# Adaptive-norm attention block: sliding-window and forget-gated heads, gated output projection

A Trainium2 kernel in Tile, and a series of changes to it. Each change is traced through the code, then its result is given.

The kernel normalises `x` into fp16 high and low halves in `hT` and runs projection units from `punits` between the steps of two attention phases, first sliding-window heads and then forget-gated heads. TensorE multiplies the split operands into PSUM banks handed out by `bank()`, ScalarE and VectorE evacuate them, and DMAs park attention outputs in `o_d` and gates in `z_d`. Work that must follow a matmul by some distance is queued with `after(n, f)` and issued by the n-th later `tick()`; the forget-gated loop has two ticks per step and 20 steps per head. During head 7 the output stage starts: `Out.load` brings one row tile of `o_d` and `z_d` on chip, `Out.turn` transposes and gates it into `self.hl`, and `Out.product` multiplies it with the split output weights in `ounits` order. Slots of the pools and the dependencies between instructions in written order keep the buffers apart.

## The inputs

The reference program's inputs, by name, type and shape:

~~~text
x: float32 [1, 2048, 1024]
c: float32 [1, 1024]
positions: int32 [1, 2048]
w_ada: float32 [1, 1024, 3072]
b_ada: float32 [1, 3072]
g_pre: float32 [1, 1024]
w_in: float32 [1, 1024, 3336]
b_fgate: float32 [1, 8]
sinks: float32 [1, 8]
w_out: float32 [1, 1024, 1024]
g_post: float32 [1, 1024]
~~~

## The kernel

This version passes the check below. Parts that the changes do not touch are left out, as marked.

~~~python
import math
from contextlib import ExitStack
import concourse.bass as bass
import concourse.tile as tile
from concourse import mybir
from concourse.bass_isa import ReduceOp
from concourse.masks import make_identity
from concourse._compat import with_exitstack
F32 = mybir.dt.float32
F32R = mybir.dt.float32r
F16 = mybir.dt.float16
BF16 = mybir.dt.bfloat16
I32 = mybir.dt.int32
AF = mybir.ActivationFunctionType
ALU = mybir.AluOpType
AX = mybir.AxisListType
P = 128
S = 2048
D = 1024
KT = D // P
NB = S // P
CH = 512
NCH = S // CH
HALF = 1024
EPS = 1e-6
PS_SCALE = 2.0 ** -25
NEG = -1.0e30
VB = P + 8
LIFT = 10.0 * math.log(2.0)
LIFT_A = 3.0 * math.log(2.0)
XA, XB, XC = 2.0 ** 15, 2.0 ** 6, 2.0 ** -5
XM, XR, VW = 66, 69, 129
TWO_PI = 2.0 * math.pi
OFF_QA, OFF_KA, OFF_VA, OFF_FA, OFF_ZA = 0, 512, 1024, 1536, 1544
OFF_QB, OFF_KB, OFF_VB, OFF_ZB = 2056, 2568, 2696, 2824
# ... lines 36 to 52 left out
):
    nc = tc.nc
    V, A, G, PE, SP = nc.vector, nc.scalar, nc.gpsimd, nc.tensor, nc.sync
    xs, os_ = x[0], out[0]
    w_ada0, w_in0, w_out0 = w_ada[0], w_in[0], w_out[0]
    DRAM = bass.MemoryType.DRAM
    PSUM = bass.MemoryType.PSUM
    dram = ctx.enter_context(tc.tile_pool(name="dram", bufs=1, space=DRAM))
    bkx = ExitStack()
    ps_bk = bkx.enter_context(tc.tile_pool(name="ps_bk", bufs=1, space=PSUM, reuse_waits="tile"))
    psx = ExitStack()
    ps_x = psx.enter_context(tc.tile_pool(name="ps_x", bufs=5, space=PSUM, reuse_waits="tile"))
    const = ctx.enter_context(tc.tile_pool(name="const", bufs=1))
    small = ctx.enter_context(tc.tile_pool(name="small", bufs=4))
    o_d = [dram.tile([CH, D], F32, name=f"o_d{t}") for t in range(NCH)]
    z_d = dram.tile([KT, P, S], F32, name="z_d")
    cs_d = dram.tile([32, S], F32, name="cs_d")
    sn_d = dram.tile([2, 32, S], F32, name="sn_d")
    mx_d = [dram.tile([P, 1], F32, name=f"mx_d{n}") for n in range(3)]
    def sm(n, tag):
        return small.tile([P, n], F32, tag=tag, name=tag)
    def pow2_floor(dst, src, bits_tag):
        t = sm(1, bits_tag)
        V.tensor_scalar(t[:], src, 1.0e-30, None, op0=ALU.max)
        V.tensor_scalar(dst.bitcast(I32), t[:].bitcast(I32), 0x7F800000, None, op0=ALU.bitwise_and)
    def rsqrt_mean(dst, ss, n):
# ... lines 79 to 81 left out
        h = small.tile([P, n], I32, tag="rs_h", name="rs_h")
        V.tensor_scalar(h[:], v[:].bitcast(I32), 1, None, op0=ALU.logical_shift_right)
        V.tensor_scalar(y[:].bitcast(I32), h[:], -1, 0x5F3759DF, op0=ALU.mult, op1=ALU.add)
        for it in range(3):
# ... lines 86 to 88 left out
            V.tensor_scalar(t[:], t[:], -0.5, 1.5, op0=ALU.mult, op1=ALU.add)
            y2 = dst if it == 2 else sm(n, "rs_y")
            V.tensor_tensor(y2[:], y[:], t[:], op=ALU.mult)
            y = y2
    right = ExitStack()
    hpx = ExitStack()
    hpool = hpx.enter_context(tc.tile_pool(name="hpool", bufs=1))
    wpool = right.enter_context(tc.tile_pool(name="wpool", bufs=2, side="right"))
    wpq = right.enter_context(tc.tile_pool(name="wpq", bufs=1, side="right"))
    mxp = right.enter_context(tc.tile_pool(name="mxp", bufs=3, side="right"))
    early = ExitStack()
    def early_pool(name, bufs):
        return early.enter_context(tc.tile_pool(name=name, bufs=bufs, side="right", reuse_waits="tile"))
    xin, hst, vbw = early_pool("xin", 5), early_pool("hst", 3), early_pool("vbw", 1)
    swx = ExitStack()
    swc = swx.enter_context(tc.tile_pool(name="swc", bufs=1))
    hT = [hpool.tile([P, 2, KT, CH], F16, name=f"hT{i}") for i in range(NCH)]
    cosT = swc.tile([P, S], F32, name="cosT")
    sinT = swc.tile([P, S], F32, name="sinT")
    pH = const.tile([P, 1], F32, name="pH")
    Gp = const.tile([P, KT], F32, name="Gp")
    Shp = const.tile([P, KT], F32, name="Shp")
    ident = const.tile([P, P], F32, name="ident")
    identb = const.tile([P, P], BF16, name="identb")
    identh = const.tile([P, P], F16, name="identh")
    dmaskT = const.tile([P, P], BF16, name="dmaskT")
    lift = const.tile([P, 1], F32, name="lift")
    pfl = const.tile([P, 1], F32, name="pfl")
    csum = const.tile([P, 8, NB], F32, name="csum")
    dmask = const.tile([P, P], BF16, name="dmask")
    triu = const.tile([P, P], F32, name="triu")
    ones = const.tile([P, P], F32, name="ones")
    sil = const.tile([P, KT], F32, name="sil")
    kf = const.tile([P, 1], F32, name="kf")
    bmask = const.tile([P, 2 * P], F32, name="bmask")
    bfg = const.tile([P, 8], F32, name="bfg")
    snk = const.tile([P, 8], F32, name="snk")
    def kappa(pw, name):
        kap = const.tile([P, 1], F32, name=f"kap_{name}")
        V.tensor_scalar(kap[:], pw[:], pH[:], 0.125, op0=ALU.mult, op1=ALU.mult)
        return kap
    bk = [ps_bk.tile([P, CH], F32, name=f"bk{n}") for n in range(3)]
    held, order_ = set(), [0, 1, 2]
    def bank(hold=False):
        n = next(n for n in order_ if n not in held)
        order_.remove(n)
        order_.append(n)
        if hold:
            held.add(n)
        return n
    def release(n):
        held.discard(n)
        order_.remove(n)
        order_.append(n)
    late = []
    def after(n, f):
        late.append([n, f])
    def tick():
        now = [f for n, f in late if n <= 1]
        late[:] = [[n - 1, f] for n, f in late if n > 1]
        for f in now:
            f()
    wq = {}
    kaps_seen = []
    def w_load(key, pieces):
        width = VB if key == "vb" else P
        raw = (vbw if key == "vb" else wpool).tile([P, KT, width], F32, tag="wraw", name=f"wr_{key}")
        o = 0
        for col0, n in pieces:
            G.dma_start(raw[:, :, o:o + n], w_in0[:, col0:col0 + n].rearrange("(k p) n -> p k n", p=P))
            o += n
        wq[key] = [raw]
    def w_max(key):
        mx = sm(1, "w_mx")
        V.tensor_reduce(mx[:], wq[key][0][:], axis=AX.XY, op=ALU.max, apply_absolute_value=True)
        md = mx_d[len(kaps_seen) % 3]
        kaps_seen.append(key)
        G.dma_start(md[:], mx[:])
        wq[key].append(md)
    def w_back(key):
        mxr = mxp.tile([P, P], F32, tag="mxr", name="mxr")
        G.dma_start(mxr[:], wq[key].pop().rearrange("p o -> (p o)").partition_broadcast(P))
        wq[key].append(mxr)
    def w_split(key, floor):
        raw, mxr = wq[key]
        mx2 = sm(1, "w_mx2")
        V.tensor_reduce(mx2[:], mxr[:], axis=AX.X, op=ALU.max)
        pw = sm(1, "w_pw")
        pow2_floor(pw[:], mx2[:], "w_p2")
        if floor:
            V.tensor_tensor(pw[:], pw[:], pfl[:], op=ALU.max)
        sw = sm(1, "w_sw")
        V.reciprocal(sw[:], pw[:])
        V.tensor_scalar(sw[:], sw[:], 2.0 ** 14, None, op0=ALU.mult)
        width = VB if key == "vb" else P
        pool = vbw if key == "vb" else wpq if key[0] in "qk" else wpool
        whl = pool.tile([P, 2, KT, width], F16, tag="whl", name=f"wh_{key}")
        A.activation(whl[:, 0], raw[:], AF.Identity, scale=sw[:])
        V.scalar_tensor_tensor(whl[:, 1], raw[:], sw[:], whl[:, 0], op0=ALU.mult, op1=ALU.subtract)
        wq[key] = whl
        return pw
    scl, isc, czs, facs, kaps = {}, {}, {}, {}, {}
    def col(name):
        return const.tile([P, 1], F32, name=name)
    def w_done(key):
        kind, j = key[:2], key[2:]
        pw = w_split(key, kind == "qk")
        if kind == "qk":
            kap = kappa(pw, key)
            scl[key] = col(f"scl_{key}")
            V.tensor_scalar(scl[key][:], kap[:], kap[:], 0.125, op0=ALU.mult, op1=ALU.mult)
            isc[key] = col(f"isc_{key}")
            V.reciprocal(isc[key][:], scl[key][:])
        elif kind == "qb":
            kap = kappa(pw, key)
            scl[key] = col(f"scl_{key}")
            V.tensor_scalar(scl[key][:], kap[:], kaps["kb"][:], 0.125, op0=ALU.mult, op1=ALU.mult)
        elif kind in ("va", "kb", "vb"):
            kaps[key] = kappa(pw, key)
            if kind == "vb":
                V.tensor_scalar(kf[:], kaps[key][:], PS_SCALE, None, op0=ALU.mult)
        else:
            czs[key] = col(f"cz_{key}")
            V.tensor_scalar(czs[key][:], pw[:], pH[:], 2.0 ** -29, op0=ALU.mult, op1=ALU.mult)
            facs[key] = col(f"fac_{key}")
            V.tensor_tensor(facs[key][:], kaps["vb" if kind == "zb" else f"va{j}"][:], czs[key][:], op=ALU.mult)
    def pieces(key):
        kind, j = key[:2], int(key[2:] or 0)
        if kind == "vb":
            return [(OFF_VB, P), (OFF_FA, 8)]
        if kind == "qk":
            return [(OFF_QA + j * 64, 64), (OFF_KA + j * 64, 64)]
        return [({"qb": OFF_QB, "kb": OFF_KB, "va": OFF_VA, "za": OFF_ZA, "zb": OFF_ZB}[kind] + j * P, P)]
    def proj_units(key, ci, evac):
        st_ = {}
        def unit(k):
            if k == 0:
                st_[0] = bank(True)
            whl, ps = wq[key], bk[st_[0]][:]
            for n, (a, b) in enumerate(((0, 0), (0, 1), (1, 0))):
                PE.matmul(ps, whl[:, a, k, :], hT[ci][:, b, k, :],
                          start=(k == 0 and n == 0), stop=(k == KT - 1 and n == 2))
            if k == KT - 1:
                evac(ps, lambda: release(st_[0]))
        return [lambda k=k: unit(k) for k in range(KT)]
    def value_units(key, ci, dst):
        st_ = {}
        def unit(n_):
            if n_ == 0:
                st_[0] = bank(True)
# ... lines 239 to 248 left out
                def low():
                    for h in range(2):
                        V.scalar_tensor_tensor(lo[:, :, h], pv4[:, :, h], PS_SCALE, hi[:, :, h],
                                               op0=ALU.mult, op1=ALU.subtract)
                    release(st_[0])
                after(2, low)
        return [lambda n=n: unit(n) for n in range(8)]
    def evac_z(kt, key, ci):
        def evac(ps, free):
            t = op_.tile([P, CH], F32, tag="tz", name="tz")
            def mul():
                V.scalar_tensor_tensor(t[:], t[:], 1.0, ps, op0=ALU.add, op1=ALU.mult)
                free()
                G.dma_start(z_d[kt, :, ci * CH:(ci + 1) * CH], t[:])
            after(1, lambda: A.activation(t[:], ps, AF.Tanh, scale=czs[key][:]))
            after(2, mul)
        return evac
    xt, rstd = {}, {}
    def load_x(t):
        xt[t] = xin.tile([P, D], F32, tag="xt", name=f"xt{t}")
        SP.dma_start(xt[t][:], xs[t * P:(t + 1) * P, :])
    def squares(ci):
        rstd[ci] = sm(4, "ss"), sm(4, "rst")
        for u in range(4):
            junk = hst.tile([P, D], BF16, tag="junk", name="junk", bufs=1)
            A.activation(junk[:], xt[ci * 4 + u][:], AF.Square, accum_out=rstd[ci][0][:, u:u + 1])
    def normal(ci):
        ss, rst = rstd.pop(ci)
        rsqrt_mean(rst, ss[:], 4)
        for u in range(4):
            t = ci * 4 + u
            V.tensor_scalar(xt[t][:], xt[t][:], rst[:, u:u + 1], None, op0=ALU.mult)
    def turn_x(ci, k):
        px = ps_x.tile([P, CH], F32, tag="x", name="px")
        for u in range(4):
            PE.transpose(px[:, u * P:(u + 1) * P], xt[ci * 4 + u][:, k * P:(k + 1) * P], ident[:])
        hf = hst.tile([P, CH], F32, tag="hf", name="hf")
        def split():
            V.tensor_copy(hT[ci][:, 0, k, :], hf[:])
            V.tensor_tensor(hT[ci][:, 1, k, :], hf[:], hT[ci][:, 0, k, :], op=ALU.subtract)
# ... lines 289 to 291 left out
    st = start.enter_context(tc.tile_pool(name="start", bufs=1, reuse_waits="tile"))
    wad = start.enter_context(tc.tile_pool(name="wad", bufs=8, reuse_waits="tile"))
    with tc.manual_schedule():
        rows = st.tile([P, P], F32, name="rows")
        posi = st.tile([P, CH], I32, name="posi")
        ifr = st.tile([P, 1], F32, name="ifr")
# ... lines 298 to 304 left out
        def load_ada(half, k):
            wa[half, k] = wad.tile([P, D], F32, tag="wa", name=f"wa{half}{k}")
            SP.dma_start(wa[half, k][:], w_ada0[k * P:(k + 1) * P, half * D:(half + 1) * D])
# ... lines 308 to 322 left out
        cols = st.tile([P, 40], F32, name="cols")
        V.tensor_copy(cols[:], bk[0][:, :40])
        th = st.tile([P, KT], F32, name="th")
        A.activation(th[:], cols[:, 0:8], AF.Tanh, scale=0.5)
        hc = st.tile([P, KT], F32, name="hc")
# ... lines 328 to 338 left out
        zero = st.tile([P, 2 * P], F32, name="zero")
        V.memset(zero[:], 0.0)
        bm1 = st.tile([P, 2 * P], F32, name="bm1")
        G.affine_select(bm1[:], zero[:], [[-1, 2 * P]], ALU.is_ge, NEG, base=P, channel_multiplier=1)
        G.affine_select(bmask[:], bm1[:], [[1, 2 * P]], ALU.is_ge, NEG, base=-1, channel_multiplier=-1)
        dm32 = st.tile([P, P], F32, name="dm32")
        G.affine_select(dm32[:], zero[:, :P], [[-1, P]], ALU.is_ge, NEG, base=0, channel_multiplier=1)
        dm32t = st.tile([P, P], F32, name="dm32t")
        G.affine_select(dm32t[:], zero[:, :P], [[1, P]], ALU.is_ge, NEG, base=0, channel_multiplier=-1)
        G.affine_select(triu[:], ones[:], [[1, P]], ALU.is_ge, 0.0, base=0, channel_multiplier=-1)
        ang = st.tile([P, CH], F32, name="ang")
        kh = st.tile([P, CH], F32, name="kh")
        kl = st.tile([P, CH], F32, name="kl")
        V.tensor_copy(ang[:], posi[:])
        V.tensor_scalar(ang[:], ang[:], ifr[:], None, op0=ALU.mult)
        MAGIC = 1.5 * 2.0 ** 23
# ... lines 355 to 369 left out
        PI_IN = 3.1415925
        V.tensor_scalar(ang[:], ang[:], PI_IN, -PI_IN, op0=ALU.min, op1=ALU.max)
        sp_ = st.tile([P, CH], F32, name="sp_")
        sn_ = st.tile([P, CH], F32, name="sn_")
        cs_ = st.tile([P, CH], F32, name="cs_")
# ... lines 375 to 389 left out
        acc = st.tile([P, D], F32, name="acc")
# ... lines 391 to 404 left out
        def col8(name):
            return st.tile([P, KT], F32, name=name)
# ... lines 407 to 418 left out
        bmx = st.tile([P, 1], F32, name="bmx")
        V.tensor_reduce(bmx[:], bnd[:], axis=AX.X, op=ALU.max)
        PE.transpose(bk[0][0:1, 0:P], bmx[:], ident[:])
        bm = st.tile([1, 1], F32, name="bm")
        V.tensor_reduce(bm[:], bk[0][0:1, 0:P], axis=AX.X, op=ALU.max)
        PE.matmul(bk[0][:, P:P + 1], ones[0:1, :], bm[:], start=True, stop=True)
        pow2_floor(pH[:], bk[0][:, P:P + 1], "p2t")
        ipH = st.tile([P, 1], F32, name="ipH")
# ... lines 427 to 430 left out
        V.tensor_scalar(Shp[:], shf[:], ipH[:], None, op0=ALU.mult)
        tick()
        for k in range(5, KT):
            tick()
            turn_x(0, k)
        for t in range(5, 9):
            load_x(t)
        tick()
        tick()
        for key in ("kb", "vb"):
            w_done(key)
        tick()
    start.close()
    fx = {}
    def open_fox():
        early.close()
        fxv = right.enter_context(tc.tile_pool(name="fxv", bufs=1, side="right", reuse_waits="tile"))
        vt = fx["vt"] = fxv.tile([P, NB, 8, VW], F16, name="vt")
        lk = fx["lk"] = fxv.tile([P, NB, XR], F16, name="lk")
        fx["lq"] = [fxv.tile([P, 4, XR], F16, name=f"lq{n}") for n in range(2)]
# ... lines 451 to 457 left out
    def va_units(j, ci):
        rows_ = slice(4 * ci, 4 * ci + 4)
        heads = slice(2 * j, 2 * j + 2)
        return value_units(f"va{j}", ci, lambda: (fx["vt"][:, rows_, heads, 0:64], fx["vt"][:, rows_, heads, 65:VW]))
    swa = ExitStack()
    def swa_pool(name, bufs, **kw):
        return swa.enter_context(tc.tile_pool(name=name, bufs=bufs, reuse_waits="tile", **kw))
# ... lines 465 to 473 left out
    fl = fap.tile([P, NB, 8], F32, name="fl")
    kst = [kvp.tile([P, 2, S], F16, name=f"kst{g}") for g in range(2)]
    vb = kvp.tile([P, NB, 2, P], F16, name="vb")
    def evac_rope(ci, finish, pool):
        cols_ = slice(ci * CH, (ci + 1) * CH)
        def evac(ps, free):
            qf = swt.tile([P, CH], F32, tag="qf", name="qf")
            qs = swt.tile([P, CH], F32, tag="qs", name="qs")
            qc = op_.tile([P, CH], F32, tag="tz", name="qc")
            stg = pool.tile([P, 2, CH], F16, tag="st", name="stb")
            def copy():
                A.activation(qf[:], ps, AF.Copy, scale=PS_SCALE)
                for r in range(4):
                    SP.dma_start(qs[32 * r:32 * r + 32, :], qf[32 * (r ^ 1):32 * (r ^ 1) + 32, :])
            def cos():
                V.scalar_tensor_tensor(qc[:], ps, PS_SCALE, cosT[:, cols_], op0=ALU.mult, op1=ALU.mult)
                free()
            def low():
                V.tensor_tensor(stg[:, 1, :], qc[:], stg[:, 0, :], op=ALU.subtract)
                finish(stg)
            after(1, copy)
            after(2, cos)
            after(5, lambda: G.tensor_tensor(qs[:], qs[:], sinT[:, cols_], op=ALU.mult))
            after(6, lambda: V.tensor_tensor(qc[:], qc[:], qs[:], op=ALU.add))
            after(7, lambda: A.activation(stg[:, 0, :], qc[:], AF.Copy))
            after(8, low)
        return evac
    def kb_units(ci):
        cols_ = slice(ci * CH, (ci + 1) * CH)
        def finish(stg):
            for g in range(2):
                for h in range(2):
                    SP.dma_start(kst[g][64 * h:64 * h + 64, :, cols_], stg[64 * g:64 * g + 64, :, :])
        return proj_units("kb", ci, evac_rope(ci, finish, stp))
    def vb_units(ci):
        st_ = {}
        def unit(n_):
            u = n_ // 2
            if n_ % 4 == 0:
# ... lines 513 to 522 left out
                def high():
                    for h in range(2):
                        A.activation(vb[:, t0:t0 + 2, h, 0:64], ps2[:, :, 64 * h:64 * h + 64], AF.Copy, scale=PS_SCALE)
                def low():
                    for h in range(2):
                        V.scalar_tensor_tensor(vb[:, t0:t0 + 2, h, 64:128], ps2[:, :, 64 * h:64 * h + 64], PS_SCALE,
                                               vb[:, t0:t0 + 2, h, 0:64], op0=ALU.mult, op1=ALU.subtract)
                    V.scalar_tensor_tensor(fl[:, t0:t0 + 2, :], ps2[:, :, P:VB], kf[:],
                                           bfg[:].unsqueeze(1).broadcast_to([P, 2, 8]), op0=ALU.mult, op1=ALU.add)
                    release(n)
# ... lines 533 to 535 left out
    def gates():
        nf = fap.tile([P, NB, 8], F32, name="nf")
        V.tensor_scalar(nf[:], fl[:], -1.0, None, op0=ALU.mult)
        na = fap.tile([P, NB, 8], F32, name="na")
        V.tensor_tensor(na[:], fl[:], nf[:], op=ALU.min)
        def logs():
            A.activation(na[:], na[:], AF.Exp)
            A.activation(na[:], na[:], AF.Ln, bias=1.0)
        def sums():
# ... lines 545 to 549 left out
            cm = fap.tile([P, 2, NB, 8], F32, name="cm")
            V.tensor_copy(cm[:].rearrange("p a t h -> p (a t h)"), pc[:, 0:2 * P])
            tot = fap.tile([P, 8], F32, name="tot")
            V.memset(tot[:], 0.0)
            def add4(t0):
                for t in range(t0, t0 + 4):
                    V.tensor_tensor(csum[:, :, t], cm[:, 0, t, :], tot[:], op=ALU.add)
                    V.tensor_tensor(tot[:], tot[:], cm[:, 1, t, :], op=ALU.add)
# ... lines 558 to 562 left out
    def qb_units(j, ci):
        def finish(stg):
            ab[j, ci] = stg
        return proj_units(f"qb{j}", ci, evac_rope(ci, finish, abp))
    class Window:
        def __init__(self, j, i):
            self.j, self.i, self.g = j, i, j // 2
            self.k0 = max(i - 1, 0)
            self.w = (i + 1 - self.k0) * P
            self.nk = self.w // P
        def scores(self):
            w, i = self.w, self.i
            self.pss = ps_s.tile([P, 2, CH], F32, tag="s", name="pss")
# ... lines 576 to 581 left out
        def maxima(self):
# ... lines 583 to 585 left out
            self.sm_ = sws.tile([P, 2, 2 * P + 1], F32, tag="ss", name="sm_")
# ... lines 587 to 593 left out
        def exps(self):
            w, nb_ = self.w, self.nb
            self.rs = sm(2, "b_rs")
            for h in range(2):
                A.activation(self.sm_[:, h, :w + 1], self.sm_[:, h, :w + 1], AF.Exp, bias=nb_[:, h:h + 1],
                             accum_out=self.rs[:, h:h + 1])
        def turn(self):
            nk = self.nk
            px = ps_t.tile([P, 4, P], F32, tag="t", name="pxb")
            for h in range(2):
                for b in range(nk):
                    PE.transpose(px[:, h * nk + b, :], self.sm_[:, h, b * P:(b + 1) * P], ident[:])
            self.ptt = ptp.tile([P, 8, P], F16, tag="pt", name="ptb")
            hi, lo = self.ptt[:, 0:2 * nk, :], self.ptt[:, 2 * nk:4 * nk, :]
            def low():
                V.tensor_tensor(lo, px[:, 0:2 * nk, :], hi, op=ALU.subtract)
                self.rinv = sm(2, "b_ri")
                V.reciprocal(self.rinv[:], self.rs[:])
            after(2, lambda: A.activation(hi, px[:, 0:2 * nk, :], AF.Copy))
            after(3, low)
        def pv(self):
            nk, j, i = self.nk, self.j, self.i
            po = ps_pv.tile([P, 2, 64], F32, tag="pv", name="pob")
            for h in range(2):
                for b in range(nk):
                    for n, (pp_, vv) in enumerate(((0, 0), (0, 1), (1, 0))):
                        PE.matmul(po[:, h, :], self.ptt[:, (pp_ * 2 + h) * nk + b, :],
                                  vb[:, self.k0 + b, self.g, 64 * vv:64 * vv + 64],
                                  start=(b == 0 and n == 0), stop=(b == nk - 1 and n == 2))
            def out_():
                on = onp.tile([P, P], F32, tag="on", name="on")
                V.tensor_tensor(on[:].rearrange("p (h d) -> p h d", h=2), po[:],
                                self.rinv[:].unsqueeze(2).broadcast_to([P, 2, 64]), op=ALU.mult)
                G.dma_start(o_d[i // 4][(i % 4) * P:(i % 4 + 1) * P, (4 + j) * P:(5 + j) * P], on[:])
            after(1, out_)
    pkeys, punits = [], []
    def add(key, us):
        if key not in pkeys and key not in ("kb", "vb"):
            at = len(punits) - (24 if key[:2] == "za" else 0)
            for n, (lead, f) in enumerate(((42, lambda: w_load(key, pieces(key))), (30, lambda: w_max(key)),
                                           (20, lambda: w_back(key)), (8, lambda: w_done(key)))):
                if key != "zb0" or lead == 8:
                    events.setdefault(max(at - lead, n), []).append(f)
        if key not in pkeys:
            pkeys.append(key)
        punits.extend(us)
    events = {}
    others = []
    for kind, j in (("zb", 0), ("zb", 1), ("va", 0), ("zb", 2), ("zb", 3), ("va", 1), ("va", 2)):
        key = f"{kind}{j}"
        others += [(key, va_units(j, ci) if kind == "va" else proj_units(key, ci, evac_z(4 + j, key, ci)))
                   for ci in range(NCH)]
    def at_slice(n, f):
        events.setdefault(n, []).append(f)
    for ci in range(NCH):
        n0 = len(punits)
        add("kb", kb_units(ci))
        add("vb", vb_units(ci))
        if ci < 3:
            add(*others[ci])
            mine, punits[n0:] = punits[n0:], []
            for n, u in enumerate(mine):
                punits.append(u)
                if n % 2 == 0 and n >= 8:
                    punits.append(lambda ci=ci, k=n // 2 - 4: turn_x(ci + 1, k))
            at_slice(n0 + 3, lambda ci=ci: squares(ci + 1))
            at_slice(n0 + 7, lambda ci=ci: normal(ci + 1))
# ... lines 661 to 669 left out
    N_PRO = len(punits)
# ... lines 671 to 678 left out
    N_SWA = len(punits)
    for ci in range(2):
        add("va3", va_units(3, ci))
    def evac_qk(hd, ci):
        cols_ = slice(ci * CH, (ci + 1) * CH)
        def evac(ps, free):
            T = Ts[hd % 2]
            stg = stp.tile([P, 2, CH], F16, tag="st", name="stq")
            def lo():
                V.scalar_tensor_tensor(stg[:, 1, :], ps, PS_SCALE, stg[:, 0, :], op0=ALU.mult, op1=ALU.subtract)
                free()
                for n in range(2):
                    SP.dma_start(T[0:64, n, cols_], stg[0:64, 0, :])
                SP.dma_start(T[64:128, 3, cols_], stg[64:128, 0, :])
                SP.dma_start(T[0:64, 2:4, cols_], stg[64:128, :, :])
                SP.dma_start(T[64:128, 1, cols_], stg[0:64, 1, :])
            after(1, lambda: A.activation(stg[:, 0, :], ps, AF.Copy, scale=PS_SCALE))
            after(2, lo)
        return evac
    def qk_units(hd, ci):
        return proj_units(f"qk{hd}", ci, evac_qk(hd, ci))
    def za_units(hd, n):
        j, ci = hd // 2, 2 * (hd % 2) + n
        return proj_units(f"za{j}", ci, evac_z(j, f"za{j}", ci))
# ... lines 703 to 716 left out
    def fill(n, each=None):
        for _ in range(n):
            for f in events.pop(pos[0], []):
                f()
            punits[pos[0]]()
            pos[0] += 1
            if each:
                each()
    cnt = [0]
    def tick2():
        cnt[0] += 1
        if cnt[0] % 2 == 0:
            tick()
    swa_order = tc.manual_schedule()
    with swa_order:
# ... lines 732 to 739 left out
        NW = len(windows)
        windows[0].scores()
        windows[0].maxima()
        for n, wd in enumerate(windows):
# ... lines 744 to 756 left out
            if n >= 2:
                windows[n - 2].pv()
        windows[NW - 1].turn()
        tick()
        fill(5)
        windows[NW - 2].pv()
        tick()
        fill(5)
        tick()
        fill(6)
        windows[NW - 1].pv()
        tick()
        tick()
    swa.close()
    swx.close()
    fox = ExitStack()
    def fox_pool(name, bufs, **kw):
        return fox.enter_context(tc.tile_pool(name=name, bufs=bufs, reuse_waits="tile", **kw))
    ps_st = fox_pool("ps_st", 2, space=PSUM)
    ps_po = fox_pool("ps_po", 1, space=PSUM)
    foxl, foxo = ExitStack(), ExitStack()
    op_ = foxl.enter_context(tc.tile_pool(name="opa", bufs=2, reuse_waits="tile"))
    stp = foxl.enter_context(tc.tile_pool(name="stpa", bufs=3, reuse_waits="tile"))
    fxq = fox_pool("fxq", 1, side="right")
    gat = fox_pool("gat", 1, side="right")
    fxs = ExitStack()
    fxp = fxs.enter_context(tc.tile_pool(name="fxp", bufs=2, side="right", reuse_waits="tile"))
    fxh = fxs.enter_context(tc.tile_pool(name="fxh", bufs=4, side="right", reuse_waits="tile"))
    gacc = gat.tile([P, D], F32, name="gacc")
    gw = {}
    def gate_load(k):
        gw[k] = gat.tile([P, D], F32, tag="gw", name=f"gw{k}")
        src = {KT: b_ada[0, 2 * D:3 * D].partition_broadcast(P), KT + 1: g_post[0].partition_broadcast(P)}
        G.dma_start(gw[k][:], src[k] if k in src else w_ada0[k * P:(k + 1) * P, 2 * D:3 * D])
    def gate_use(k):
        if k == 0:
            V.tensor_scalar(gacc[:], gw[k][:], sil[:, 0:1], None, op0=ALU.mult)
        elif k < KT:
            V.scalar_tensor_tensor(gacc[:], gw[k][:], sil[:, k:k + 1], gacc[:], op0=ALU.mult, op1=ALU.add)
        elif k == KT:
            for n in range(2):
                cc = slice(n * CH, (n + 1) * CH)
                pg = bk[bank()][:]
                PE.matmul(pg, ones[:], gacc[:, cc], start=True, stop=True)
                V.tensor_tensor(gw[k][:, cc], pg, gw[k][:, cc], op=ALU.add)
            V.tensor_copy(gacc[:], gw[k][:])
        else:
            V.tensor_tensor(gacc[:], gacc[:], gw[k][:], op=ALU.mult)
    def ext_rows(src, dst):
        px = bk[bank()][:]
        for u in range(4):
            PE.matmul(px[0:XR, u * P:(u + 1) * P], src[:, u, :], identh[:], start=True, stop=True)
        after(1, lambda: A.activation(dst, px[64:XR, :], AF.Copy))
    vt, lk, lq = fx["vt"], fx["lk"], fx["lq"]
    Ts = [fxq.tile([P, 4, S], F16, name=f"T{n}") for n in range(2)]
    def key_limbs(hd):
        cv = sm(NB, "a_cv")
        V.tensor_scalar(cv[:], csum[:, hd, :], isc[f"qk{hd}"][:], None, op0=ALU.mult)
        for col, x_, nx in ((64, XA, True), (65, XB, True), (68, XC, False)):
            V.tensor_scalar(lk[:, :, col], cv[:], 1.0 / x_, None, op0=ALU.mult)
            if nx:
                cv2 = sm(NB, "a_cv")
                V.scalar_tensor_tensor(cv2[:], lk[:, :, col], -x_, cv[:], op0=ALU.mult, op1=ALU.add)
                cv = cv2
    def key_rows(hd, c_):
        ext_rows(lk[:, 4 * c_:4 * c_ + 4, :], Ts[hd % 2][64:XR, 2, c_ * CH:(c_ + 1) * CH])
    mxt = {}
    def max_units(hd, ci):
        T = Ts[hd % 2]
# ... lines 826 to 850 left out
        def ext():
            ext_rows(lq[ci % 2], T[64:XR, 0, ci * CH:(ci + 1) * CH])
# ... lines 853 to 855 left out
    class Step:
        def __init__(self, hd, ci, blocks, first, last):
            self.hd, self.ci, self.first, self.last = hd, ci, first, last
            self.blocks, o = [], 0
            for b in blocks:
                u0 = max(0, b - 4 * ci)
                self.blocks.append((b, u0, o))
                o += CH - u0 * P
            self.w = o
        def scores(self):
            T, ci = Ts[self.hd % 2], self.ci
            self.st = ps_st.tile([P, 2 * CH], F32, tag="st", name="sta")
# ... lines 868 to 876 left out
        def exp32(self):
            self.p32 = fxp.tile([P, 2 * CH], F32, tag="p32", name="p32")
            A.activation(self.p32[:, :self.w], self.st[:, :self.w], AF.Exp, scale=scl[f"qk{self.hd}"][:], bias=lift[:])
        def exp16(self):
            self.ph = fxh.tile([P, 2, 2 * CH], F16, tag="ph", name="pha")
            A.activation(self.ph[:, 0, :self.w], self.st[:, :self.w], AF.Exp, scale=scl[f"qk{self.hd}"][:], bias=lift[:])
        def low(self):
            V.tensor_tensor(self.ph[:, 1, :self.w], self.p32[:, :self.w], self.ph[:, 0, :self.w], op=ALU.subtract)
        def pv(self):
            hd, ph = self.hd, self.ph
            if self.first:
                self.po_[0] = ps_po.tile([P, 4, 65], F32, tag="po", name="poa")
            po = self.po_[0]
            for n, (b, u0, o) in enumerate(self.blocks):
                for u in range(u0, 4):
# ... lines 892 to 895 left out
                    PE.matmul(po[:, u, :], ph[:, 1, pq], vt[:, b, hd, 0:65], start=False,
                              stop=(self.last and n == len(self.blocks) - 1))
            if self.last:
                rinv = sm(4, "a_ri")
                V.reciprocal(rinv[:], po[:, :, 64])
                on = op_.tile([P, 4, 64], F32, tag="ona", name="ona")
                V.tensor_tensor(on[:], po[:, :, 0:64], rinv[:].unsqueeze(2).broadcast_to([P, 4, 64]), op=ALU.mult)
                SP.dma_start(o_d[self.ci][:, hd * 64:(hd + 1) * 64].rearrange("(u p) d -> p u d", p=P), on[:])
        po_ = {}
    steps = []
    for hd in range(8):
        for ci in range(NCH):
            bl = [[b, b + 1] for b in range(0, 4 * ci + 4, 2)]
            steps += [Step(hd, ci, b, n == 0, n == len(bl) - 1) for n, b in enumerate(bl)]
    NS = len(steps) // 8
    munits, ext = [], None
    for hd in range(8):
        for ci in range(NCH):
            us, ext2 = max_units(hd, ci)
            munits += us[:2] + ([ext] if ext else []) + us[2:]
            ext = ext2
    munits.append(ext)
    M_HEAD, M_LEAD, PV_LAG = 44, 26, 2
    def w_slot(n):
        return oio["w"][:, n // KT, n % KT, :]
    def open_out():
        nonlocal op_, stp
        foxl.close()
        hpx.close()
        wo = foxo.enter_context(tc.tile_pool(name="wo", bufs=1, reuse_waits="tile"))
        op_ = foxo.enter_context(tc.tile_pool(name="opo", bufs=2, reuse_waits="tile"))
        stp = foxo.enter_context(tc.tile_pool(name="stpo", bufs=3, reuse_waits="tile"))
        oio["w"] = wo.tile([P, 2, KT, D], F32R, name="wohl")
    w_raw = {}
    def w_out_load(m):
        k, cc = m // 2, slice((m % 2) * CH, (m % 2 + 1) * CH)
        w_raw[m] = stp.tile([P, CH], F32, tag="st", name=f"wo{m}")
        SP.dma_start(w_raw[m][:], w_out0[k * P:(k + 1) * P, cc])
    def w_out_split(m):
        k, cc = m // 2, slice((m % 2) * CH, (m % 2 + 1) * CH)
        fac = facs[f"za{k}" if k < 4 else f"zb{k - 4}"]
        raw, hi = w_raw.pop(m), w_slot(k)[:, cc]
        A.activation(hi, raw[:], AF.Copy, scale=fac[:])
        V.scalar_tensor_tensor(w_slot(8 + k)[:, cc], raw[:], fac[:], hi.bitcast(F32), op0=ALU.mult, op1=ALU.subtract)
    oio = {}
    class Out:
        def __init__(self, t):
            self.t = t
        def load(self):
            t = self.t
            rows_ = slice(t * P, (t + 1) * P)
            self.o = Ts[0][:, t % 2, :].bitcast(F32)
            SP.dma_start(self.o, o_d[t // 4][(t % 4) * P:(t % 4 + 1) * P, :])
            self.z = Ts[0][:, 2 + t % 2, :].bitcast(F32).rearrange("p (k n) -> p k n", k=KT)
            SP.dma_start(self.z, z_d[:, :, rows_].rearrange("k p n -> p k n"))
        def turn(self, h):
            px = bk[bank()][:].rearrange("p (k n) -> p k n", k=4)
            ks = slice(4 * h, 4 * h + 4)
            for k in range(4):
                PE.transpose(px[:, k, :], self.o[:, (4 * h + k) * P:(4 * h + k + 1) * P], ident[:])
            if h == 0:
                self.hl = [wpool.tile([P, KT, P], F32R, tag=tag, name=f"oz_{tag}") for tag in ("wraw", "whl")]
            hi, lo = self.hl[0][:, ks, :], self.hl[1][:, ks, :]
            after(1, lambda: V.tensor_tensor(self.z[:, ks, :], px, self.z[:, ks, :], op=ALU.mult))
            after(2, lambda: A.activation(hi, self.z[:, ks, :], AF.Copy))
            after(3, lambda: V.tensor_tensor(lo, self.z[:, ks, :], hi.bitcast(F32), op=ALU.subtract))
        def product(self, n, k):
            cc = slice(n * CH, (n + 1) * CH)
            if k == 0:
                self.b = bank(True)
                if n == 0:
                    self.ss = sm(2, "y_ss")
                else:
                    self.x = oio["x"]()
                    SP.dma_start(self.x[:], xs[self.t * P:(self.t + 1) * P, :])
            py, b = bk[self.b][:], self.b
            for m_, (i, j) in enumerate(((0, 0), (0, 1), (1, 0))):
                PE.matmul(py, self.hl[i][:, k, :], w_slot(8 * j + k)[:, cc],
                          start=(k == 0 and m_ == 0), stop=(k == KT - 1 and m_ == 2))
            if k < KT - 1:
                return
            def evac():
                if n == 0:
                    self.y = oio["y"]()
                junk = stp.tile([P, 2, CH], BF16, tag="st", name="yj")
                A.activation(junk[:, 0, :], py, AF.Square, accum_out=self.ss[:, n:n + 1])
                V.tensor_tensor(self.y[:, cc], py, gacc[:, cc], op=ALU.mult)
                release(b)
            after(1, evac)
            if n == 1:
                after(3, self.store)
        def store(self):
            ss, y = self.ss, self.y
            V.tensor_tensor(ss[:, 0:1], ss[:, 0:1], ss[:, 1:2], op=ALU.add)
            rst = sm(1, "y_rs")
            rsqrt_mean(rst, ss[:, 0:1], 1)
            V.scalar_tensor_tensor(y[:], y[:], rst[:], self.x[:], op0=ALU.mult, op1=ALU.add)
            SP.dma_start(os_[self.t * P:(self.t + 1) * P, :], y[:])
    outs = [Out(t) for t in range(NB)]
    ounits = []
    for t in range(NB):
        for q in range(16):
            ounits.append(lambda t=t, q=q: outs[t].product(q // 8, q % 8))
            if t + 1 < NB and q in (4, 7):
                ounits.append(lambda t=t, q=q: outs[t + 1].turn(int(q == 7)))
    opos = [0]
    N_IN = 2 * 18
    oio["x"] = lambda: wpq.tile([P, D], F32, tag="whl", name="xr")
    oio["y"] = lambda: gat.tile([P, D], F32, tag="gw", name="yg")
    def ofill(n, each=None):
        for _ in range(n):
            n_, q = divmod(opos[0], 18)
            if q == 0 and n_ + 2 < NB:
                outs[n_ + 2].load()
            ounits[opos[0]]()
            opos[0] += 1
            if each:
                each()
    with tc.manual_schedule():
        mi = 0
        for n in range(2):
            for c_ in range(NCH):
                ext_rows(lq[0], Ts[n][64:XR, 0, c_ * CH:(c_ + 1) * CH])
                tick()
        fill(8, tick2)
        key_limbs(0)
        for c_ in range(NCH):
            key_rows(0, c_)
            tick()
        while pos[0] < N_V3 or mi < M_LEAD:
            if pos[0] < N_V3:
                fill(1)
            if mi < M_LEAD and pos[0] >= N_QK0 - 10:
                munits[mi]()
                mi += 1
            tick2()
        for _ in range(3):
            tick()
        steps[0].scores()
        p0, p_tot = pos[0], len(punits) - pos[0]
        w_all = sum(s.w for s in steps[:7 * NS])
        w_acc = 0
        for s, stp_ in enumerate(steps):
            hd, r = divmod(s, NS)
            w_acc += stp_.w
            npn = p0 + min(p_tot, 14 + p_tot * w_acc // w_all) - pos[0]
            fil = fill
            if hd == 7 and r >= 8:
                npn, fil = N_IN * (r - 7) // (NS - 8) - opos[0], ofill
            m_goal = min(len(munits), M_LEAD + int(round((s + 1) * M_HEAD / NS)))
            todo = []
            nmn = m_goal - mi
            a = b = 0
            while a < npn or b < nmn:
                if b >= nmn or (a < npn and a * nmn <= b * npn):
                    todo.append(lambda: fil(1))
                    a += 1
                else:
                    todo.append(munits[mi + b])
                    b += 1
            mi = m_goal
            half = (len(todo) + 1) // 2
            if r == 2 and hd + 1 < 8:
                key_limbs(hd + 1)
            if s + 1 < len(steps):
                steps[s + 1].scores()
            stp_.exp32()
            tick()
            if s:
                steps[s - 1].low()
            for u in todo[:half]:
                u()
            stp_.exp16()
            tick()
            if s >= PV_LAG:
                steps[s - PV_LAG].pv()
            for u in todo[half:]:
                u()
            if 3 <= r < 7 and hd + 1 < 8:
                key_rows(hd + 1, r - 3)
            if hd == 7 and r == 0:
                open_out()
            if hd == 7 and 1 <= r <= 8:
                w_out_split(2 * r - 2)
                w_out_split(2 * r - 1)
            if hd == 7 and r < 8:
                w_out_load(2 * r)
                w_out_load(2 * r + 1)
            if hd == 7 and r in (4, 5):
                outs[r - 4].load()
            if hd == 7 and r == 6:
                outs[0].turn(0)
                outs[0].turn(1)
            if s % 8 == 0 and s // 8 < KT + 2:
                gate_load(s // 8)
            if s % 8 == 6 and s // 8 < KT + 2:
                gate_use(s // 8)
        assert pos[0] == len(punits) and mi == len(munits) and opos[0] == N_IN and not events
        tick()
        steps[-1].low()
        for n in range(PV_LAG, 0, -1):
            steps[-n].pv()
        tick()
        tick()
        fxs.close()
        oiop = fox_pool("oio", 2, side="right")
        oio["x"] = lambda: oiop.tile([P, D], F32, tag="xr", name="xr")
        oio["y"] = lambda: oiop.tile([P, D], F32, tag="yg", name="yg")
        ofill(len(ounits) - opos[0], tick2)
        for _ in range(4):
            tick()
    foxo.close()
    fox.close()
    bkx.close()
    right.close()
_INS = ["x", "c", "positions", "w_ada", "b_ada", "g_pre", "w_in", "b_fgate", "sinks", "w_out", "g_post"]
_OUTS = [((1, S, D), "float32")]
def kernel(**inputs):
# ... lines 1114 to 1120 left out
    for name in _INS:
        a = _np.ascontiguousarray(inputs[name])
        arrays[f"in_{name}_dram"] = a
        args.append(nc.dram_tensor(f"in_{name}_dram", a.shape, _mybir.dt.from_np(a.dtype), kind="ExternalInput").ap())
    freq = _np.array([[10000.0 ** (-(j % 32) / 32.0)] for j in range(P)], _np.float32)
    arrays["in_freq_dram"] = freq
    args.append(nc.dram_tensor("in_freq_dram", freq.shape, _mybir.dt.from_np(freq.dtype), kind="ExternalInput").ap())
    for i, (shape, dtype) in enumerate(_OUTS):
        dt = _mybir.dt.from_np(_np.dtype(dtype))
        args.append(nc.dram_tensor(f"out_{i}_dram", shape, dt, kind="ExternalOutput").ap())
# ... lines 1131 to 1135 left out
~~~

## The check

Each version is built for the chip and then run in the instruction-level simulator with its race detector on. The run must end, and the outputs must be finite and agree with the reference within bounds. A version can fail by a data race (a PSUM bank conflict among them), a semaphore race, a deadlock, NaN or inf, wrong values, a read of memory that it has not written, or a refusal by the build. The simulator fills memory that was never written with NaN and refuses most reads of bytes that still belong to an earlier tile. Tile gives a tile its slot at its first write; tiles of one tag take their slots in the order in which the code first writes them, while other ready work may be reordered; a deadlock over slots is found when the kernel is built.

## Change 1, to the kernel above

~~~diff
--- before.py
+++ after.py
@@ -1004,8 +1004,8 @@
     oio["y"] = lambda: gat.tile([P, D], F32, tag="gw", name="yg")
     def ofill(n, each=None):
         for _ in range(n):
-            n_, q = divmod(opos[0], 18)
-            if q == 0 and n_ + 2 < NB:
+            n_, q = divmod(opos[0] - 2, 18)
+            if opos[0] >= 2 and q == 0 and 2 <= n_ + 2 < NB:
                 outs[n_ + 2].load()
             ounits[opos[0]]()
             opos[0] += 1
~~~

The change shifts the counter by which `ofill` triggers `outs[n_ + 2].load()`, so that each load is issued two units later. Two things are to be checked: whether every `Out` from 2 to 15 is still loaded once and before its own `turn`, and whether each load overwrites its part of `Ts[0]` only after the earlier tile's `turn` and delayed reads of `self.z` have been issued.

Each row tile but the last adds 18 units: products at offsets 0 to 4, `turn(0)` of the next tile at 5, products at 6 to 8, `turn(1)` at 9, products at 10 to 17. With the shifted counter `q == 0` holds at `opos[0] = 18 * n_ + 2`; at 0 and 1 the remainder is 16 and 17. `n_` from 0 to 13 loads tiles 2 to 15 once each. The `turn(0)` of `outs[n_ + 2]` is unit `18 * n_ + 23`, which is 21 units after its load.

The load reuses the `Ts[0]` parts of `outs[n_]`, whose last `z` read is queued by `after(3, ...)`. For `n_ = 0` the turns end step 6; two ticks in step 7 and the first of step 8 precede unit 2.

For `n_ = 1`, `turn(1)` is unit 9 in step 11 and the load is unit 20 in step 14, with four ticks in steps 12 and 13. For `n_ = 2`, unit 27 opens step 17, and its three ticks pass by the end of step 18, before unit 38. Later turns are 11 units ahead under `tick2`, which gives at least five ticks. Every read is issued before its overwrite.

Verdict: it passes the check.

Result: the version passed the check.

## Change 2, to the kernel above

~~~diff
--- before.py
+++ after.py
@@ -1090,7 +1090,8 @@
                 gate_load(s // 8)
             if s % 8 == 6 and s // 8 < KT + 2:
                 gate_use(s // 8)
-        assert pos[0] == len(punits) and mi == len(munits) and opos[0] == N_IN and not events
+        assert pos[0] == len(punits) and mi == len(munits) and not events
+        tick()
         tick()
         steps[-1].low()
         for n in range(PV_LAG, 0, -1):
~~~

The change drops `opos[0] == N_IN` from the assertion after the step loop and adds one `tick()` before `steps[-1].low()`. Two things are to be checked: whether every callback left in `late` still follows the instructions it depends on when it runs one tick earlier, and whether `opos[0]` still ends the loop at a position where rebinding `oio["x"]` and `oio["y"]` is sound.

The last output unit of the step loop is unit 35, `outs[1].product(1, 7)`, which queues `evac` with count 1 and `self.store` with count 3. `tick()` lowers every count by one and runs those that are due, so an additional tick leaves the order inside `late` unchanged: `evac` still comes two ticks before `store`.

What moves is `store`, from the second tick after the two `pv()` calls to the first. It reads `ss` and `y`, written by `evac` at or before the tick in front of `steps[-1].low()`, and `self.x`, loaded at unit 28. `steps[-1].low()` and the `pv()` calls read `p32` and `ph`, which `exp32` and `exp16` issue directly, and `vt`; no output callback writes these.

At `r == 19` the pace is `36 * 12 // 12 - opos[0]`, so `opos[0]` is 36 and the dropped condition was true. Unit 36 is the first product of `outs[2]`. Tiles 0 and 1 took `oio["x"]` at units 10 and 28 and `oio["y"]` after units 8 and 26; the next calls belong to units 46 and 44. The rebinding falls between two tiles, and `fxs.close()` still follows both `pv()` calls.

Verdict: it passes the check.

Result: the version passed the check.

## Change 3, on top of change 1

~~~diff
--- before.py
+++ after.py
@@ -91,8 +91,7 @@
             V.tensor_tensor(y2[:], y[:], t[:], op=ALU.mult)
             y = y2
     right = ExitStack()
-    hpx = ExitStack()
-    hpool = hpx.enter_context(tc.tile_pool(name="hpool", bufs=1))
+    hpool = right.enter_context(tc.tile_pool(name="hpool", bufs=1, side="right"))
     wpool = right.enter_context(tc.tile_pool(name="wpool", bufs=2, side="right"))
     wpq = right.enter_context(tc.tile_pool(name="wpq", bufs=1, side="right"))
     mxp = right.enter_context(tc.tile_pool(name="mxp", bufs=3, side="right"))
@@ -774,9 +773,8 @@
         return fox.enter_context(tc.tile_pool(name=name, bufs=bufs, reuse_waits="tile", **kw))
     ps_st = fox_pool("ps_st", 2, space=PSUM)
     ps_po = fox_pool("ps_po", 1, space=PSUM)
-    foxl, foxo = ExitStack(), ExitStack()
-    op_ = foxl.enter_context(tc.tile_pool(name="opa", bufs=2, reuse_waits="tile"))
-    stp = foxl.enter_context(tc.tile_pool(name="stpa", bufs=3, reuse_waits="tile"))
+    op_ = fox_pool("opa", 2)
+    stp = fox_pool("stpa", 3)
     fxq = fox_pool("fxq", 1, side="right")
     gat = fox_pool("gat", 1, side="right")
     fxs = ExitStack()
@@ -917,15 +915,9 @@
     munits.append(ext)
     M_HEAD, M_LEAD, PV_LAG = 44, 26, 2
     def w_slot(n):
-        return oio["w"][:, n // KT, n % KT, :]
-    def open_out():
-        nonlocal op_, stp
-        foxl.close()
-        hpx.close()
-        wo = foxo.enter_context(tc.tile_pool(name="wo", bufs=1, reuse_waits="tile"))
-        op_ = foxo.enter_context(tc.tile_pool(name="opo", bufs=2, reuse_waits="tile"))
-        stp = foxo.enter_context(tc.tile_pool(name="stpo", bufs=3, reuse_waits="tile"))
-        oio["w"] = wo.tile([P, 2, KT, D], F32R, name="wohl")
+        i, r = divmod(n, 4)
+        a, m = divmod(r, 2)
+        return hT[i][:, a, 4 * m:4 * m + 4, :].rearrange("p k n -> p (k n)").bitcast(F32R)
     w_raw = {}
     def w_out_load(m):
         k, cc = m // 2, slice((m % 2) * CH, (m % 2 + 1) * CH)
@@ -944,10 +936,10 @@
         def load(self):
             t = self.t
             rows_ = slice(t * P, (t + 1) * P)
-            self.o = Ts[0][:, t % 2, :].bitcast(F32)
-            SP.dma_start(self.o, o_d[t // 4][(t % 4) * P:(t % 4 + 1) * P, :])
-            self.z = Ts[0][:, 2 + t % 2, :].bitcast(F32).rearrange("p (k n) -> p k n", k=KT)
-            SP.dma_start(self.z, z_d[:, :, rows_].rearrange("k p n -> p k n"))
+            self.o = wpool.tile([P, D], F32, tag="wraw", name="onat")
+            SP.dma_start(self.o[:], o_d[t // 4][(t % 4) * P:(t % 4 + 1) * P, :])
+            self.z = wpool.tile([P, KT, P], F32, tag="whl", name="zc")
+            SP.dma_start(self.z[:], z_d[:, :, rows_].rearrange("k p n -> p k n"))
         def turn(self, h):
             px = bk[bank()][:].rearrange("p (k n) -> p k n", k=4)
             ks = slice(4 * h, 4 * h + 4)
@@ -992,14 +984,14 @@
             V.scalar_tensor_tensor(y[:], y[:], rst[:], self.x[:], op0=ALU.mult, op1=ALU.add)
             SP.dma_start(os_[self.t * P:(self.t + 1) * P, :], y[:])
     outs = [Out(t) for t in range(NB)]
-    ounits = []
+    ounits = [lambda: outs[0].turn(0), lambda: outs[0].turn(1)]
     for t in range(NB):
         for q in range(16):
             ounits.append(lambda t=t, q=q: outs[t].product(q // 8, q % 8))
             if t + 1 < NB and q in (4, 7):
                 ounits.append(lambda t=t, q=q: outs[t + 1].turn(int(q == 7)))
     opos = [0]
-    N_IN = 2 * 18
+    N_IN = 2 + 2 * 18
     oio["x"] = lambda: wpq.tile([P, D], F32, tag="whl", name="xr")
     oio["y"] = lambda: gat.tile([P, D], F32, tag="gw", name="yg")
     def ofill(n, each=None):
@@ -1038,10 +1030,10 @@
         for s, stp_ in enumerate(steps):
             hd, r = divmod(s, NS)
             w_acc += stp_.w
-            npn = p0 + min(p_tot, 14 + p_tot * w_acc // w_all) - pos[0]
+            npn = p0 + min(p_tot, 8 + p_tot * w_acc // w_all) - pos[0]
             fil = fill
-            if hd == 7 and r >= 8:
-                npn, fil = N_IN * (r - 7) // (NS - 8) - opos[0], ofill
+            if hd == 7 and r >= 7:
+                npn, fil = N_IN * (r - 6) // (NS - 7) - opos[0], ofill
             m_goal = min(len(munits), M_LEAD + int(round((s + 1) * M_HEAD / NS)))
             todo = []
             nmn = m_goal - mi
@@ -1073,19 +1065,14 @@
                 u()
             if 3 <= r < 7 and hd + 1 < 8:
                 key_rows(hd + 1, r - 3)
-            if hd == 7 and r == 0:
-                open_out()
             if hd == 7 and 1 <= r <= 8:
                 w_out_split(2 * r - 2)
                 w_out_split(2 * r - 1)
             if hd == 7 and r < 8:
                 w_out_load(2 * r)
                 w_out_load(2 * r + 1)
-            if hd == 7 and r in (4, 5):
-                outs[r - 4].load()
-            if hd == 7 and r == 6:
-                outs[0].turn(0)
-                outs[0].turn(1)
+            if hd == 7 and r in (5, 6):
+                outs[r - 5].load()
             if s % 8 == 0 and s // 8 < KT + 2:
                 gate_load(s // 8)
             if s % 8 == 6 and s // 8 < KT + 2:
@@ -1104,7 +1091,6 @@
         ofill(len(ounits) - opos[0], tick2)
         for _ in range(4):
             tick()
-    foxo.close()
     fox.close()
     bkx.close()
     right.close()
~~~

The change stores the split output weights in `hT`, loads `self.o` and `self.z` into `wpool` tiles, makes the first turns units of `ounits`, and retunes the fill pace. Two things are to be checked: whether the two `whl` slots of `wpool` suffice for the `zc` tiles and `self.hl[1]` together, and whether `w_out_split` writes `hT` only after the last projection unit that reads it.

`outs[0].load()` and `outs[1].load()` in steps 5 and 6 fill both `whl` slots with `zc` tiles. `self.hl[1]` is a third `whl` tile, first written by `lo` of half 0 at the second tick of step 8. The first `zc` stays live until `lo` of half 1, which writes that same third tile; the other waits for the turns of `outs[1]`. Two slots do not suffice.

`w_out_split` starts at `r == 1` of head 7. By the end of head 6 `w_acc` equals `w_all`, so every projection unit has been issued; `hT` is safe.

In step 8 unit 2 calls `outs[2].load()`. Its `onat` needs a `wraw` slot, and `outs[1].o` and `self.hl[0]` of `outs[0]` hold both. The first is freed by unit 11, the second by unit 19. TensorE stops sooner, no later than unit 4, `product(0, 2)`: the last of the three units of step 8 is issued after that step's second tick and reads what `lo` never writes. `onat` waits for good.

Unit 2 also reads `self.hl[1]` ahead of `lo`; the slot circle is found at build, before any simulation.

Verdict: it deadlocks.

Result: the version deadlocked.

~~~text
DeadlockException: Deadlock detected!
Tile onat_15320 (needed by I-15321, InstDMACopy from kernel.py::940) is waiting for a slot of tag 'wraw' of pool 'wpool' (bufs=2); all of that tag's slots are held by onat_15247, oz_wraw_15263.
If the tiles on a line above must be live at the same time, raise bufs= for their tag or give some of them another tag.
  line 1117, in kernel: with _tile.TileContext(nc) as tc:
~~~
